# Start-up of the attention mixer: PE warm-up matmuls, reordered first loads and splits, and a term order for the fp32r product groups

A Trainium2 kernel in Tile, reviewed for correctness before it was run.

## The reference

~~~python
import math
import jax, jax.numpy as jnp
from jax import lax
import numpy as np
D_MODEL = 1024
BATCH = 1
SEQ = 512
DEPTH = 2
DEC_BATCH = 1
DEC_SEQ = 256
PAST_LEN = 128
N_MIXERS = 2
N_ATTN_LAYERS = (DEPTH + 1) // 2
N_CONV_LAYERS = DEPTH // 2
HEAD_DIM = 64
N_HEADS = D_MODEL // HEAD_DIM
N_KV_HEADS = N_HEADS // 4
Q_PER_KV = N_HEADS // N_KV_HEADS
WINDOW = 128
BLOCK = 128
N_BUCKETS = 32
MAX_DISTANCE = 128
CONV_WIDTH = 3
D_FF = 4 * D_MODEL
PLE_DIM = 256
EPS = 1e-6
NEG_INF = -1e30
kernel_name = "hybrid_swa_shortconv_encoder"
def rms_norm(x, g):
    xf = x.astype(jnp.float32)
    y = xf * lax.rsqrt(jnp.mean(xf * xf, axis=-1, keepdims=True) + EPS)
    return (y * g.astype(jnp.float32)).astype(x.dtype)
def t5_bucket(rel):
    half = N_BUCKETS // 2
    max_exact = half // 2
    ret = jnp.where(rel > 0, half, 0)
    n = jnp.abs(rel)
    nf = jnp.maximum(n, 1).astype(jnp.float32)
    large = max_exact + (jnp.log(nf / max_exact) / math.log(MAX_DISTANCE / max_exact)
                         * (half - max_exact)).astype(jnp.int32)
    large = jnp.minimum(large, half - 1)
    return ret + jnp.where(n < max_exact, n, large)
def band_geometry(rel_bias):
    rel = (jnp.arange(3 * BLOCK)[None, :] - BLOCK) - jnp.arange(BLOCK)[:, None]
    in_window = jnp.abs(rel) <= WINDOW
    bias = rel_bias[t5_bucket(rel)].astype(jnp.float32)
    bias = jnp.transpose(bias, (2, 0, 1)).reshape(N_KV_HEADS, Q_PER_KV, BLOCK, 3 * BLOCK)
    return bias, in_window
def window_attention(h, w_qkv, w_o, sink, band_bias, in_window):
    b, s, _ = h.shape
    nb = s // BLOCK
    qkv = h @ w_qkv
    nq = N_HEADS * HEAD_DIM
    nk = N_KV_HEADS * HEAD_DIM
    q = qkv[..., :nq].reshape(b, nb, BLOCK, N_KV_HEADS, Q_PER_KV, HEAD_DIM)
    k = qkv[..., nq:nq + nk].reshape(b, s, N_KV_HEADS, HEAD_DIM)
    v = qkv[..., nq + nk:].reshape(b, s, N_KV_HEADS, HEAD_DIM)
    pad = ((0, 0), (BLOCK, BLOCK), (0, 0), (0, 0))
    kp = jnp.pad(k, pad)
    vp = jnp.pad(v, pad)
    sink_logit = sink.astype(jnp.float32).reshape(1, N_KV_HEADS, Q_PER_KV, 1, 1)
    scale = HEAD_DIM ** -0.5
    def block_fn(n):
        qb = lax.dynamic_index_in_dim(q, n, axis=1, keepdims=False)
        kb = lax.dynamic_slice_in_dim(kp, n * BLOCK, 3 * BLOCK, axis=1)
        vb = lax.dynamic_slice_in_dim(vp, n * BLOCK, 3 * BLOCK, axis=1)
        key_pos = n * BLOCK - BLOCK + jnp.arange(3 * BLOCK)
        valid = in_window & ((key_pos >= 0) & (key_pos < s))[None, :]
        logits = jnp.einsum('bqgrd,bkgd->bgrqk', qb, kb,
                            preferred_element_type=jnp.float32) * scale + band_bias
        logits = jnp.where(valid, logits, NEG_INF)
        m = jnp.maximum(jnp.max(logits, axis=-1, keepdims=True), sink_logit)
        pexp = jnp.exp(logits - m)
        denom = jnp.sum(pexp, axis=-1, keepdims=True) + jnp.exp(sink_logit - m)
        probs = (pexp / denom).astype(vb.dtype)
        return jnp.einsum('bgrqk,bkgd->bqgrd', probs, vb)
    out = lax.map(block_fn, jnp.arange(nb))
    out = jnp.moveaxis(out, 0, 1).reshape(b, s, nq)
    return out @ w_o
def short_conv(h, w_in, conv_w, w_out):
    s = h.shape[1]
    b_gate, c_gate, u = jnp.split(h @ w_in, 3, axis=-1)
    z = c_gate * u
    half = CONV_WIDTH // 2
    zp = jnp.pad(z, ((0, 0), (half, half), (0, 0)))
    conv = zp[:, 0:s] * conv_w[0]
    for t in range(1, CONV_WIDTH):
        conv = conv + zp[:, t:t + s] * conv_w[t]
    return (b_gate * conv) @ w_out
def trunk(x, p, rel_bias, attn_w_qkv, attn_w_o, attn_sink, conv_w_in, conv_w, conv_w_out,
          mlp_w_up, mlp_w_down, ple_w_gate, ple_w_proj, norm_mix, norm_mlp, norm_ple, final_norm):
    band_bias, in_window = band_geometry(rel_bias)
    for i in range(DEPTH):
        j = i // N_MIXERS
        h = rms_norm(x, norm_mix[i])
        if i % N_MIXERS == 0:
            x = x + window_attention(h, attn_w_qkv[j], attn_w_o[j], attn_sink[j], band_bias, in_window)
        else:
            x = x + short_conv(h, conv_w_in[j], conv_w[j], conv_w_out[j])
        h = rms_norm(x, norm_mlp[i])
        x = x + jnp.square(jax.nn.relu(h @ mlp_w_up[i])) @ mlp_w_down[i]
        gate = jax.nn.sigmoid(rms_norm(x, norm_ple[i]) @ ple_w_gate[i])
        x = x + (p[i] @ ple_w_proj[i]) * gate
    return rms_norm(x, final_norm)
def setup_inputs(seed: int = 0) -> dict:
    key = jax.random.key(seed)
    ks = jax.random.split(key, 20)
    f32 = jnp.float32
    D = D_MODEL
    qkv_w = (N_HEADS + 2 * N_KV_HEADS) * HEAD_DIM
    def nrm(k, shape, scale):
        return jax.random.normal(k, shape, f32) * scale
    return {
        "x_prompt": nrm(ks[0], (BATCH, SEQ, D), 1.0),
        "x_sample": nrm(ks[1], (DEC_BATCH, DEC_SEQ, D), 1.0),
        "p_prompt": nrm(ks[2], (DEPTH, BATCH, SEQ, PLE_DIM), 1.0),
        "p_sample": nrm(ks[3], (DEPTH, DEC_BATCH, DEC_SEQ, PLE_DIM), 1.0),
        "rel_bias": nrm(ks[4], (N_BUCKETS, N_HEADS), 0.3),
        "attn_w_qkv": nrm(ks[5], (N_ATTN_LAYERS, D, qkv_w), D ** -0.5),
        "attn_w_o": nrm(ks[6], (N_ATTN_LAYERS, N_HEADS * HEAD_DIM, D), (N_HEADS * HEAD_DIM) ** -0.5),
        "attn_sink": nrm(ks[7], (N_ATTN_LAYERS, N_HEADS), 0.5),
        "conv_w_in": nrm(ks[8], (N_CONV_LAYERS, D, 3 * D), D ** -0.5),
        "conv_w": nrm(ks[9], (N_CONV_LAYERS, CONV_WIDTH, D), CONV_WIDTH ** -0.5),
        "conv_w_out": nrm(ks[10], (N_CONV_LAYERS, D, D), D ** -0.5),
        "mlp_w_up": nrm(ks[11], (DEPTH, D, D_FF), D ** -0.5),
        "mlp_w_down": nrm(ks[12], (DEPTH, D_FF, D), D_FF ** -0.5),
        "ple_w_gate": nrm(ks[13], (DEPTH, D, D), D ** -0.5),
        "ple_w_proj": nrm(ks[14], (DEPTH, PLE_DIM, D), PLE_DIM ** -0.5),
        "norm_mix": 1.0 + nrm(ks[15], (DEPTH, D), 0.05),
        "norm_mlp": 1.0 + nrm(ks[16], (DEPTH, D), 0.05),
        "norm_ple": 1.0 + nrm(ks[17], (DEPTH, D), 0.05),
        "final_norm": 1.0 + nrm(ks[18], (D,), 0.05),
    }
def reference(x_prompt, x_sample, p_prompt, p_sample, rel_bias, attn_w_qkv, attn_w_o, attn_sink,
              conv_w_in, conv_w, conv_w_out, mlp_w_up, mlp_w_down, ple_w_gate, ple_w_proj,
              norm_mix, norm_mlp, norm_ple, final_norm):
    y_prompt = trunk(x_prompt, p_prompt, rel_bias, attn_w_qkv, attn_w_o, attn_sink, conv_w_in, conv_w,
                     conv_w_out, mlp_w_up, mlp_w_down, ple_w_gate, ple_w_proj,
                     norm_mix, norm_mlp, norm_ple, final_norm)
    y_sample = trunk(x_sample, p_sample, rel_bias, attn_w_qkv, attn_w_o, attn_sink, conv_w_in, conv_w,
                     conv_w_out, mlp_w_up, mlp_w_down, ple_w_gate, ple_w_proj,
                     norm_mix, norm_mlp, norm_ple, final_norm)
    return (y_prompt, y_sample)
_drawn_inputs = setup_inputs
def setup_inputs(seed=0):
    import zlib
    import numpy as np
    out = dict(_drawn_inputs(seed))
    spreads = {}
    factors = {'attn_sink': 54.835, 'norm_ple': 6.243}
    for name, (base, spread) in spreads.items():
        noise = np.random.default_rng([zlib.crc32(name.encode()), seed]).standard_normal(out[name].shape)
        drawn = base * np.exp(spread * noise) if base else spread * noise
        out[name] = __import__('jax').numpy.asarray(drawn.astype(out[name].dtype))
    for name, factor in factors.items():
        out[name] = (out[name] * factor).astype(out[name].dtype)
    return out
~~~

## The kernel before

This version passed the check below.

Parts that the change does not touch are left out, as marked.

~~~python
import itertools
from contextlib import ExitStack
import numpy as np
import concourse.bass as bass
import concourse.tile as tile
from concourse import mybir
from concourse._compat import with_exitstack
from concourse.masks import make_identity
F32 = mybir.dt.float32
F32R = mybir.dt.float32r
AF = mybir.ActivationFunctionType
ALU = mybir.AluOpType
PSUM = bass.MemoryType.PSUM
DRAM = bass.MemoryType.DRAM
P = 128
D = 1024
KB = D // P
SEQS = (512, 256)
T = sum(SEQS)
HEADS, KV, HD = 16, 4, 64
REP = HEADS // KV
FF = 4096
EPS = 1e-6
NEG = -1e30
CH = 1024
BM, BO, BT, BL = 1, 1, 2, 5
NA = 1
FG = 4
NG = FF // (FG * P)
H = T // 2
SKEW = 511
ROWS = 32
EXP_LN = "natural_log_exp_and_others"
BACC = dict(dynamic_dma_scratch_size=512)
@with_exitstack
def trunk_kernel(ctx: ExitStack, tc: tile.TileContext, a: dict, out: bass.AP):
    nc = tc.nc
    act, dve, pe = nc.scalar, nc.vector, nc.tensor
    const = ctx.enter_context(tc.tile_pool(name="const", bufs=1))
    main = ctx.enter_context(tc.tile_pool(name="main", bufs=1))
    slots = ctx.enter_context(tc.tile_pool(name="slots", bufs=1))
    wp = ctx.enter_context(tc.tile_pool(name="wp", bufs=2))
    stat = ctx.enter_context(tc.tile_pool(name="stat", bufs=1))
    dram = ctx.enter_context(tc.tile_pool(name="dram", bufs=1, space=DRAM))
    pair_of_banks = ctx.enter_context(tc.tile_pool(name="psB", bufs=2, space=PSUM))
    act.preload_act_table_set(EXP_LN)
    tmp, turn, shift = None, 0, 2
    vec = const.tile([P, 7 * KB + 3 * KB], F32, name="vec")
    def gain(i, m):
        return vec[:, i * KB + m : i * KB + m + 1]
    def tap(t, m):
        return vec[:, (7 + t) * KB + m : (7 + t) * KB + m + 1]
    sink = const.tile([P, HEADS], F32, name="sink")
    ident = const.tile([P, P], F32, name="ident")
    make_identity(nc, ident[:])
    ones32 = const.tile([P, P], F32, name="ones32")
    dve.memset(ones32[:], 1.0)
    ones = const.tile([P, P], F32R, name="ones")
    dve.tensor_copy(ones[:], ones32[:])
    eps = const.tile([P, 1], F32, name="eps")
    dve.memset(eps[:], EPS)
    def split(hi, lo, src):
        first = act.activation(hi, src, AF.Copy)
        dve.tensor_tensor(lo, src, hi.bitcast(F32), ALU.subtract)
        return first.ins
    def fetch(src):
        raw = wp.tile([P, CH], F32, name="wraw", bufs=3)
        nc.sync.dma_start(raw[:, : src.shape[1]], src)
        return raw
    def weight(src, n, raw=None, tag="w"):
        m = CH if src is None else src.shape[1]
        if raw is None:
            raw = fetch(src)
        pool, bufs = (wp, 2) if tag == "w" else (more, 1)
        hi, lo = (pool.tile([P, CH], F32R, tag=f"{tag}{p}", name=f"{tag}{p}", bufs=bufs) for p in ("hi", "lo"))
        split(hi[:, :m], lo[:, :m], raw[:, :m])
        return blocks(hi[:, :m], n), blocks(lo[:, :m], n)
    BANKS = {"A": 4, "C": 2, "B": 2}
    def bank(tag, name):
        pool = pair_of_banks if tag == "B" else psum
        return pool.tile([P, 512], F32, tag=tag, name=name, bufs=BANKS[tag])
    def fresh(name="mm", n=1, tag=None):
        nonlocal shift
        if tag is None:
            shift += 1
            tag = "ACAB"[shift % 4]
        return bank(tag, name) if n == 1 else [bank(tag, name) for _ in range(n)]
    def both(name="mm", tag=None):
        return [t[:, :H] for t in fresh(name, 2, tag)]
    def pieces(ps):
        return [(t, H * i, H * i + H) for i, t in enumerate(ps)]
    def group2(ps, terms, first=True, last=True):
        n = len(terms)
        for i, (wh, wl, xh, xl) in enumerate(terms):
            for j, (w, x) in enumerate(((wh, xh), (wh, xl), (wl, xh))):
                for t, o, e in pieces(ps):
                    pe.matmul(t, lhsT=w, rhs=x[:, o:e], start=first and i == 0 and j == 0, stop=last and i == n - 1 and j == 2)
    def group(ps, terms, tokens=T):
        n = len(terms)
        for i, (wh, wl, xh, xl) in enumerate(terms):
            for j, (w, x) in enumerate(((wh, xh), (wh, xl), (wl, xh))):
                for o in range(0, tokens, 512):
                    e = min(o + 512, tokens)
                    pe.matmul(
                        ps[:, o:e],
                        lhsT=w,
                        rhs=x[:, o:e],
                        start=i == 0 and j == 0,
                        stop=i == n - 1 and j == 2,
                    )
    more = None
    def slot(i, name, dt=F32R, n=T):
        return (slots if i < 32 else more).tile([P, n], dt, tag=f"S{i}", name=name)
    def big(name, dt=F32):
        nonlocal turn
        if more is None:
            return tmp.tile([P, T], dt, tag="t", name=name)
        turn += 1
        return tmp.tile([P, T], dt, tag=f"q{turn % 6}", name=name, bufs=1)
    def terms_of(w, xs, col=0):
        hi, lo = w
        c = slice(col, col + P)
        return [(wh[:, c], wl[:, c], xh, xl) for wh, wl, xh, xl in zip(hi, lo, *xs)]
    def blocks(t, n):
        m = t.shape[1] // n
        return [t[:, i * m : (i + 1) * m] for i in range(n)]
    class Norm:
        n = T
        def __init__(self, i, name, places, acc, rstd=None):
            self.i, self.name, self.places, self.rplace = i, name, places, rstd
            self.xs = [], []
            self.acc = slot(acc, f"acc_{name}", F32)[:, : self.n]
        def block(self, m, xb):
            g = gain(self.i, m)
            hi, lo = (slot(self.places[8 * p + m], f"xs_{self.name}") for p in range(2))
            self.xs[0].append(hi[:])
            self.xs[1].append(lo[:])
            act.activation(hi[:], xb, AF.Copy, scale=g)
            dve.scalar_tensor_tensor(lo[:], xb, g, hi[:].bitcast(F32), ALU.mult, ALU.subtract)
            self.square(m, xb)
        def square(self, m, xb):
            if not self.begun:
                self.begun = True
                act.activation(self.acc, xb, AF.Square)
            else:
                sq = self.temp("sq")
                act.activation(sq, xb, AF.Square)
                dve.tensor_tensor(self.acc, self.acc, sq, ALU.add)
        def temp(self, name, dt=F32):
            if more is not None:
                return big(name, dt)[:, : self.n]
            return tmp.tile([P, T], dt, tag="n", name=name, bufs=3)[:, : self.n]
        aside = temp
# ... lines 154 to 163 left out
        def sum_squares(self, psum, also=None, parts=None, tag=None):
            n = self.n
            ah, al = parts or self.acc_parts()
            terms = [(ones, ah), (ones, al)]
            if also is not None:
                sq = self.temp("sq")
                dve.tensor_tensor(sq, also, also, ALU.mult)
                terms.append((ones32, sq))
            if more is None:
                t = psum.tile([P, 1024], F32, tag="mm", name="ss")
# ... lines 174 to 176 left out
            for t, o, e in out:
                for i, (w, z) in enumerate(terms):
                    pe.matmul(t, lhsT=w[:], rhs=z[:, o:e], start=i == 0, stop=i == len(terms) - 1)
            return out
        def rstd(self, psum, ss=None):
            for step in self.rstd_steps(psum, ss):
                step()
            return self.r
        def rstd_steps(self, psum, ss=None):
# ... lines 186 to 199 left out
            def result():
                if self.rplace is None:
                    self.r = stat.tile([P, n], F32, tag="rstd", name=f"rstd_{self.name}")[:]
# ... lines 203 to 207 left out
    class Norm7(Norm):
# ... lines 209 to 213 left out
        def place(self):
            return slot(self.free.pop(0), "xs7")
        def aside(self, name, dt=F32):
            if name in self.spare:
                return slot(self.spare[name], name, dt)[:]
            return self.temp(name, dt)
        def plain_block(self, m, xb):
            g = gain(self.i, m)
            if m < KB // 2:
                for j, t in enumerate((self.place(), slot(self.x12.pop(0), "x12"))):
                    src = xb[:, j * H : j * H + H]
                    hi, lo = t[:, :H], t[:, H:]
# ... lines 226 to 228 left out
            else:
                hi, lo = self.place(), self.place()
                act.activation(hi[:], xb, AF.Copy, scale=g)
                dve.scalar_tensor_tensor(lo[:], xb, g, hi[:].bitcast(F32), ALU.mult, ALU.subtract)
                for j, k in enumerate(("x21", "x22")):
                    self.xs[k][m - KB // 2] = hi[:, j * H : j * H + H], lo[:, j * H : j * H + H]
        def block(self, m, xb):
# ... lines 236 to 239 left out
        def copied(self, *ms):
            self.q = getattr(self, "q", [])
            for m in ms:
                q = big("q")
                act.activation(q[:], x(m), AF.Copy, scale=gain(self.i, m))
                self.q.append(q)
            if len(self.q) == 2:
                (q1, q2), self.q = self.q, []
                return Sums(q1, q2, [self.free.pop(0) for _ in range(4)], self.xs, m % (KB // 2))
    class Sums:
        def __init__(self, q1, q2, places, xs, m):
            self.q1, self.q2, self.places, self.xs, self.m = q1, q2, places, xs, m
        def keep(self, t, names):
            for j, k in enumerate(names):
                self.xs[k][self.m] = tuple(p[:, j * H : j * H + H] for p in t)
        def t13(self):
# ... lines 256 to 302 left out
    class Weights7:
        def __init__(self, src1, src2, plain=False):
            self.plain = plain
            self.raw = [fetch(src1), fetch(src2)]
            self.src = src1, src2
            self.w, self.parts, self.due = {}, {}, set()
            if not plain:
                self.s = [more.tile([P, CH], F32, tag=f"sum{i}", name="sum", bufs=1) for i in range(2)]
        def sums32(self):
            (r1, r2), a = self.raw, self.s[0]
            dve.tensor_tensor(a[:, :512], r1[:, :512], r2[:, :512], ALU.add)
            dve.tensor_tensor(a[:, 512:], a[:, :512], r2[:, 512:], ALU.add)
        def sums14(self):
            (r1, r2), (a, b) = self.raw, self.s
            dve.tensor_tensor(b[:, :512], r2[:, :512], r2[:, 512:], ALU.add)
            dve.tensor_tensor(b[:, 512:], r1[:, 512:], a[:, 512:], ALU.add)
        def high(self, group):
            self.due.add(group)
            names = self.GROUPS[group]
            if group in ("s32", "s14"):
                src = self.s[group == "s14"][:]
            else:
                src = self.raw[group != "direct"][:, CH - 512 * len(names) :]
            n = len(names) * 512
            if group == "s32" or (self.plain and group == "direct"):
                tag = "z"
            else:
                tag = "v" if group == "w22" else None
            if tag is None:
                hi, lo = (wp.tile([P, CH], F32R, name=f"w{p}", bufs=2) for p in ("hi", "lo"))
            else:
                hi, lo = (more.tile([P, n], F32R, tag=f"{tag}{p}", name=f"{tag}{p}", bufs=1) for p in ("hi", "lo"))
            act.activation(hi[:], src, AF.Copy)
            self.parts[group] = hi, lo, src
            for i, k in enumerate(names):
                c = slice(512 * i, 512 * i + 512)
                self.w[k] = hi[:, c], lo[:, c]
        def added(self, group):
            self.high(group)
            self.due.remove(group)
            hi, lo, _ = self.parts[group]
            act.activation(lo[:], hi[:].bitcast(F32), AF.Copy, scale=-1.0)
            src = self.src[group != "direct"]
            nc.gpsimd.dma_start(lo[:], src[:, src.shape[1] - lo.shape[1] :], accum_op=ALU.add)
        def low(self, group):
            if group not in self.due:
                return
            self.due.remove(group)
            hi, lo, src = self.parts[group]
            dve.tensor_tensor(lo[:], src, hi[:].bitcast(F32), ALU.subtract)
        def split(self, group):
            if group not in self.parts:
                self.high(group)
            self.low(group)
        GROUPS = {
            "direct": ("w11", "w12"),
            "second": ("w21", "w22"),
            "s32": ("s3", "s2"),
            "s14": ("s1", "s4"),
            "w22": ("w22",),
        }
    def product7(ps, w, key, xs, start, step=P, col=0):
        hi, lo = w.w[key]
        rhs = xs[QS7[key]]
        ks = [(slice(step * i + col, step * i + col + P), rhs[i]) for i in range(512 // step)]
        terms = [(hi[:, c], p) for c, ps_ in ks for p in ps_] + [(lo[:, c], ps_[0]) for c, ps_ in ks]
        for i, (a, b) in enumerate(terms):
            pe.matmul(ps, lhsT=a, rhs=b, start=start and i == 0, stop=i == len(terms) - 1, skip_group_check=True)
    pj = [dram.tile([KB, P, T], F32, name=f"pj{l}") for l in range(2)]
    def mixer_attention():
        s1, s2 = ExitStack(), ExitStack()
        psum = s2.enter_context(tc.tile_pool(name="psK", bufs=3, space=PSUM))
        nonlocal tmp
        ap = s1.enter_context(tc.tile_pool(name="attn", bufs=2))
        tmp = s1.enter_context(tc.tile_pool(name="tmpA", bufs=3))
        KHI, KLO, QS = (0, 1, 4, 8), (2, 3, 5, 9), (6, 7, 14, 15, 10, 11, 12, 13)
        khh, kll, qst = {}, {}, {}
        def pair(j, name, dt=F32):
            return main.tile([P, 2, T], dt, tag=f"x{j}", name=name)
        x = [pair(j, "x_in") for j in range(KB // 2)]
        def xin(m):
            return x[m // 2][:, m % 2, :]
        ET = mybir.EngineType
        order = {ET.Activation, ET.PE, ET.DVE, ET.SP}
        norm = Norm(0, "mix0", range(16, 32), 0)
        xs = norm.xs
        split_products = False
        def products(terms):
            if not split_products:
                ps = psum.tile([P, 1024], F32, tag="mm", name="mm")
                group(ps, terms)
                yield ps[:, :T], 0, T
                return
            o = 0
            for i, n in enumerate(SEQS):
                ps = psum.tile([P, 512], F32, tag=f"mm{i}", name="mm", bufs=BM)
                group(ps, [(wh, wl, xh[:, o : o + n], xl[:, o : o + n]) for wh, wl, xh, xl in terms], n)
                yield ps[:, :n], o, o + n
                o += n
        def step(l, m, w, part, tag, vector):
            if tag == "L":
                t = ap.tile([P, T], F32, tag="L", name="pjs", bufs=BL)
            else:
                t = big("pjs")
            for ps, o, e in products(terms_of(w, part, col=m % 4 * P)):
                if vector:
                    dve.tensor_copy(t[:, o:e], ps)
                else:
                    act.activation(t[:, o:e], ps, AF.Copy)
            nc.sync.dma_start(pj[l][m], t[:])
        with tc.manual_schedule(engines=order):
            w0 = wp.tile([P, CH], F32, name="wraw", bufs=3)
            p0 = []
            for k in range(2):
                c = slice(512 * k, 512 * k + 512)
                nc.sync.dma_start(w0[:, c], a["proj"][0, 0, :, c])
                t = big("p")
                nc.sync.dma_start(t[:], a["p"][0, :, k, :])
                p0.append(t)
            w1 = fetch(a["proj"][0, 1])
            nc.sync.dma_start(vec[:], a["vec"][:])
            for m in range(KB):
                nc.sync.dma_start(xin(m), a["x"][m])
            wk = fetch(a["w_k"][0])
            rb = ap.tile([32, HEADS], F32, name="rb", bufs=1)
            nc.sync.dma_start(rb[:], a["rel_bias"][:])
            oh = ap.tile([32, 512], F32, tag="bias", name="oh", bufs=4)
            nc.sync.dma_start(oh[:], a["onehot"][:])
            mk = ap.tile([HEADS, 512], F32, tag="bias", name="mk", bufs=4)
            nc.sync.dma_start(mk[:], a["mask"][:].broadcast_to([HEADS, 512]))
            nc.sync.dma_start(sink[:], a["sink"][:].broadcast_to([P, HEADS]))
            hi = wp.tile([P, CH], F32R, name="whi", bufs=2)
            lo = wp.tile([P, CH], F32R, name="wlo", bufs=2)
            part0 = [], []
            for k in range(2):
                c = slice(512 * k, 512 * k + 512)
                split(hi[:, c], lo[:, c], w0[:, c])
                ph, pl = slot(10 + k, "p0h"), slot(12 + k, "p0l")
                split(ph[:], pl[:], p0[k][:])
                part0[0].append(ph[:])
                part0[1].append(pl[:])
            w0 = blocks(hi[:], 2), blocks(lo[:], 2)
            w1 = weight(None, 2, raw=w1)
            for i in range(KB):
                step(0, i, (w0, w1)[i // 4], part0, "L", i % 2)
                norm.block(i, xin(i))
                if i == 3:
                    wk = weight(None, KB, raw=wk)
                    wq = [fetch(a["w_q"][0])]
            bp = bank("B", "bp")
            pe.matmul(bp[:HEADS, :], lhsT=rb[:], rhs=oh[:], start=True, stop=True)
            brow = tmp.tile([HEADS, 512], F32, tag="t", name="brow")
            dve.tensor_tensor(brow[:], bp[:HEADS, :], mk[:], ALU.add)
            kps = list(products(terms_of(wk, xs)))
            wq[0] = weight(None, KB, raw=wq[0])
            ss = norm.sum_squares(psum)
        with s1:
            rawv = [fetch(a["w_v"][:, :T])]
            wq.append(fetch(a["w_q"][1]))
            skew = dram.tile([HEADS, (ROWS + 1) * SKEW], F32, name="skew")
            nc.sync.dma_start(
                skew[:, : ROWS * SKEW].rearrange("h (i m) -> h i m", i=ROWS),
                brow[:, None, :SKEW].broadcast_to([HEADS, ROWS, SKEW]),
            )
            rawv += [fetch(a["w_v"][:, o : min(o + T, 2 * CH)]) for o in (T, 2 * T)]
            r = norm.rstd(psum, ss=ss)
            def keys(c, kps):
                t = big("kt")
                for ps, o, e in kps:
                    dve.tensor_tensor(t[:, o:e], ps, r[:, o:e], ALU.mult)
                hi = big("kh", F32R)
                lo = big("kl", F32R)
                split(hi[:], lo[:], t[:])
                for j in range(2):
                    g = 2 * c + j
                    khh[g], kll[g] = slot(KHI[g], "khh"), slot(KLO[g], "kll")
                    for dst, part in ((khh[g], hi), (kll[g], lo)):
                        for i in range(2):
                            nc.sync.dma_start(
                                dst[64 * i : 64 * i + 64, :].bitcast(F32),
                                part[64 * j : 64 * j + 64, :].bitcast(F32),
                            )
            def queries(c):
                w = wq[0] if c == 0 else weight(a["w_q"][c], KB, raw=wq[1] if c == 1 else None)
                t = big("qt")
                for ps, o, e in products(terms_of(w, xs)):
                    dve.scalar_tensor_tensor(t[:, o:e], ps, HD**-0.5, r[:, o:e], ALU.mult, ALU.mult)
                hi = big("qh", F32R)
                lo = big("ql", F32R)
                split(hi[:], lo[:], t[:])
                for j in range(2):
                    h = 2 * c + j
                    qst[h] = slot(QS[h % 8], "q")
                    for i, part in enumerate((hi, lo)):
                        nc.sync.dma_start(
                            qst[h][64 * i : 64 * i + 64, :].bitcast(F32),
                            part[64 * j : 64 * j + 64, :].bitcast(F32),
                        )
            rc = ap.tile([P, T // P], F32, name="rc", bufs=1)
            rt = bank("B", "rt")
            for n in range(T // P):
                pe.transpose(rt[:, n : n + 1], r[0:1, n * P : (n + 1) * P], ident[0:1, 0:1])
            dve.tensor_copy(rc[:], rt[:, : T // P])
            keys(0, kps)
            vv = ap.tile([P, T // P, KV, 2, HD], F32R, name="vv", bufs=1)
            wv = [], []
            for i, raw in enumerate(rawv):
                m = min(T, 2 * CH - i * T)
                hi, lo = slot((4, 8, 10)[i], "wvh"), slot((5, 9, 11)[i], "wvl")
                split(hi[:, :m], lo[:, :m], raw[:, :m])
                for parts, t in zip(wv, (hi, lo)):
                    parts += blocks(t[:, :m], m // 256)
            def values(n):
                ps = bank("B", "vp")
                for k in range(KB):
                    xh, xl = (xs[i][k][:, n * P : (n + 1) * P] for i in range(2))
                    wh, wl = wv[0][k], wv[1][k]
                    pe.matmul(ps[:, :256], lhsT=xh, rhs=wh, start=k == 0, stop=False)
                    pe.matmul(ps[:, :256], lhsT=xh, rhs=wl, start=False, stop=False)
                    pe.matmul(ps[:, :256], lhsT=xl, rhs=wh, start=False, stop=k == KB - 1)
                src = ps[:, :256].rearrange("p (g d) -> p g d", g=KV)
                hi, lo = vv[:, n, :, 0, :], vv[:, n, :, 1, :]
# ... lines 525 to 531 left out
            psum = s1.enter_context(tc.tile_pool(name="psA", bufs=BM, space=PSUM))
# ... lines 533 to 536 left out
            def bands(g):
                for hp in range(2):
                    b = ap.tile([P, 2, 384], F32, name="bias", bufs=4)
# ... lines 540 to 549 left out
            def third():
                return psum.tile([P, 512], F32, tag="S", name="S", bufs=1)
            def attend(g):
# ... lines 553 to 558 left out
                for s in SEQS:
                    hi_blk = lo_blk + s // P
                    for n in range(lo_blk, hi_blk):
                        k0, k1 = max(n - 1, lo_blk), min(n + 1, hi_blk - 1)
                        nk = k1 - k0 + 1
                        w = nk * P
                        j0 = (k0 - n + 1) * P
                        mx = ap.tile([P, REP], F32, name="mx")
                        lg = []
                        for hp in range(2):
                            L = ap.tile([P, 2, 384], F32, tag="L", name="L", bufs=BL)
                            for j in range(2):
                                h = REP * g + 2 * hp + j
                                S = third() if scores % 3 == 1 else bank("B", "S")
                                scores += 1
                                q = qst[h][:, n * P : (n + 1) * P]
                                pe.matmul(S[:, :w], lhsT=q, rhs=khh[g][:, k0 * P : k0 * P + w], start=True, stop=False)
                                pe.matmul(S[:, :w], lhsT=q, rhs=kll[g][:, k0 * P : k0 * P + w], start=False, stop=True)
                                dve.tensor_tensor_reduce(
                                    L[:, j, :w],
# ... lines 579 to 585 left out
                                )
                            lg.append(L)
                        hs = slice(REP * g, REP * g + REP)
                        nm = ap.tile([P, REP], F32, name="nm")
                        dve.tensor_scalar(nm[:], mx[:], -1.0, None, ALU.mult)
                        es = ap.tile([P, REP], F32, name="es")
                        dve.tensor_tensor(es[:], sink[:, hs], mx[:], ALU.subtract)
                        act.activation(es[:], es[:], AF.Exp)
                        sm = ap.tile([P, REP], F32, name="sm")
# ... lines 595 to 605 left out
                        O = psum.tile([P, 512], F32, tag="O", name="O", bufs=BO)
                        for b in range(nk):
                            pt = psum.tile([P, 512], F32, tag="PT", name="pt", bufs=BT)
                            for h in range(REP):
                                pe.transpose(
                                    pt[:, h * P : (h + 1) * P],
                                    lg[h // 2][:, h % 2, b * P : (b + 1) * P],
# ... lines 613 to 615 left out
                            ph = ap.tile([P, 512], F32R, name="ph", bufs=2)
                            pl = ap.tile([P, 512], F32R, name="pl", bufs=2)
                            act.activation(ph[:], pt[:], AF.Copy)
                            dve.tensor_tensor(pl[:], pt[:], ph[:].bitcast(F32), ALU.subtract)
                            pe.matmul(O[:], lhsT=v, rhs=ph[:], start=b == 0, stop=False)
                            pe.matmul(O[:], lhsT=v, rhs=pl[:], start=False, stop=b == nk - 1)
                        ot = ap.tile([64, 512], F32, name="ot", bufs=1)
                        act.activation(ot[:], O[64:128, :], AF.Copy)
# ... lines 624 to 631 left out
            def split_heads(g):
                for i in range(2):
                    hi, lo = (slot(2 * p + i if g == 0 else 16 + 8 * p + 2 * g + i, "aos") for p in range(2))
                    split(hi[:], lo[:], heads[g][:, i, :])
                    aos[0].append(hi[:])
                    aos[1].append(lo[:])
            def output_part(m, w, col=0):
                for ps, o, e in products(terms_of(w, aos, col=col)):
                    dve.tensor_tensor(xa[m][:, o:e], xa[m][:, o:e], ps, ALU.add)
            def load_part(m0):
                for m in range(m0, m0 + 4):
                    xa[m] = slot((24, 25, 16, 17, 4, 5, 6, 7)[m], "xa", F32)
                    nc.sync.dma_start(xa[m][:], a["x"][m])
            def first_output():
                load_part(0)
                for j in range(2):
                    w = weight(a["w_o0"][j], 4)
                    for i in range(2):
                        output_part(2 * j + i, w, i * P)
            def second_output():
                split_heads(2)
                load_part(4)
                for m in range(4, KB):
                    output_part(m, weight(a["w_o1"][m - 4], 6))
            def keys1():
                keys(1, products(terms_of(weight(a["w_k"][1], KB), xs)))
            projw = []
            def projected(n):
                if n == 0:
                    projw.append(weight(a["proj"][1, 0], 2))
                for m in range(2 * n, 2 * n + 2):
                    step(1, m, projw[0], part1, "t", False)
            part1 = [], []
            def inputs1():
                ps = [pair(2 + p, "p1", F32R) for p in range(2)]
                for k in range(2):
                    t = fetch(a["p"][1, :, k, :])
                    split(ps[0][:, k, :], ps[1][:, k, :], t[:, :T])
                    for p in range(2):
                        part1[p].append(ps[p][:, k, :])
            beside = {
                (0, 5): (inputs1, keys1),
# ... lines 674 to 688 left out
    psum = ctx.enter_context(tc.tile_pool(name="ps", bufs=8, space=PSUM))
    more = ctx.enter_context(tc.tile_pool(name="more", bufs=1))
    tmp = ctx.enter_context(tc.tile_pool(name="tmpB", bufs=1))
    pairs = [main.tile([P, 2, T], F32, tag=f"x{j}", name="x") for j in range(KB // 2)]
# ... lines 693 to 698 left out
    ET = mybir.EngineType
    PAIRED = [m + i for m in range(KB // 2) for i in (0, KB // 2)]
    def project_add(w, src, norm, first):
        def product(i, wt):
            ps = both()
            ts = terms_of(wt, src)
            group2(ps, [ts[k] for k in (*PAIRED[:6], *PAIRED[:5:-1])])
            return ps
        def weights(i):
            return weight(w[PAIRED[i]], KB)
        def block(i, ps):
            m = PAIRED[i]
# ... lines 711 to 718 left out
        with tc.manual_schedule(engines={ET.Activation, ET.PE, ET.DVE}):
# ... lines 720 to 743 left out
            norm.plain_block(m, x(m))
            sq = big("sq")
            act.activation(sq[:], x(m), AF.Square)
            sums = norm.copied(m)
# ... lines 748 to 760 left out
    PLAIN = 2, 2
    def weave(*chains):
        for steps in itertools.zip_longest(*chains):
            for step in steps:
                if step:
                    step()
    def second_inputs(places):
        part = [], []
        ws = []
        def behind(i):
            if i < 2:
                raw = fetch(a["p"][1, :, i, :])
                hi, lo = (slot(places[2 * i + p], "p1") for p in range(2))
                split(hi[:], lo[:], raw[:, :T])
                part[0].append(hi[:])
                part[1].append(lo[:])
            elif i == 3:
                ws.append(weight(a["proj"][1, 1], 2))
            elif i == 5:
                ws.append(up_chunk(0, 0))
        def product(m):
            ps = both("pj", "ABCA"[m])
            group2(ps, terms_of(ws[0], part, col=m * P))
            return ps
        return behind, product, ws
    def first_head(norm):
        behind, product, ws = second_inputs(xs0[24:])
        w = [weight(a["w_o0"][2], 4)] * 2
        w2 = weight(a["w_o2"], 2, tag="z")
        def output(m):
            ps = both()
            if m < KB // 2:
                group2(ps, terms_of(w[m], [p[4:] for p in aos], col=m % 2 * P))
            else:
                group2(ps, terms_of(w2, [p[6:] for p in aos], col=(m - 4) * P))
            return ps
        order = [m ^ KB // 2 for m in PAIRED]
        for i, m in enumerate(order[:6]):
            if i == 1:
                w += [weight(a["w_o0"][3], 4)] * 2
            ps = output(m)
            add(m, ps, xa[m])
# ... lines 803 to 805 left out
    def first_tail(norm, places, output, product, ws):
        pjs = []
        def copied(m):
            t = slot(places[m], "pjs", F32)
            for f, o, e in pieces(pjs[m]):
                act.activation(t[:, o:e], f, AF.Copy)
            nc.sync.dma_start(pj[1][KB // 2 + m], t[:])
        norm.ready = True
        c = ws[1]
# ... lines 815 to 842 left out
    def mlp(l, norm, nxt, w, places, early, product=None, begun=None):
# ... lines 844 to 850 left out
        def squared(t):
            act.activation(t[:], t[:], AF.Square)
        def acts_of(u, y1, y2, rest):
            own = places[7 * (u % 2) : 7 * (u % 2) + 7]
            e = Acts(y1, y2, own, groups[u // 2], u % 2)
            if u < 2 * NG - 2:
                return [
                    lambda: squared(rest),
                    lambda: e.highx(0),
                    lambda: (e.highx(1), e.lowx(0), e.lowx(1), e.t13()),
# ... lines 861 to 866 left out
            def whole(i, q):
                hi, lo = slot(own[2 * i], "act"), slot(own[2 * i + 1], "act")
                split(hi[:], lo[:], q[:])
                groups[u // 2].setdefault("whole", {})[u % 2, i] = hi[:], lo[:]
            return [lambda: squared(rest), lambda: whole(1, y2), lambda: whole(0, y1)]
        def late(n=1):
            for _ in range(n):
                if pend:
                    pend.pop(0)()
        def plain_block(ps, i, w, ks=range(KB)):
            for k in ks:
                m, h = PAIRED[k] % (KB // 2), PAIRED[k] // (KB // 2)
                c = slice(P * m, P * m + P)
                hi, lo = w.w[f"w{i + 1}{h + 1}"]
                for j, (wt, part) in enumerate(((hi, 0), (hi, 1), (lo, 0))):
                    for o in range(2):
                        pe.matmul(
                            ps[o],
                            lhsT=wt[:, c],
                            rhs=xs[f"x{h + 1}{1 + o}"][m][part],
                            start=k == 0 and j == 0,
                            stop=k == KB - 1 and j == 2,
# ... lines 889 to 1094 left out
        def down(g, h, w, make, then):
            xg = groups[g]
            top, low = ([x(4 * h + 2 * i + s) for s in range(2)] for i in range(2))
            def products(ts, key, start):
                for s, t in enumerate(ts):
                    product7(t, w, key, xg, start, 2 * P, s * P)
# ... lines 1101 to 1199 left out
    def ple(norm, nxt):
        def place(m):
            return more.tile([P, CH], F32, tag=("sum0", "sum1", "zhi")[PAIRED.index(m) % 3], name="pr", bufs=1)
# ... lines 1203 to 1281 left out
    def last_ple(norm, full, rest, prs, ys, finals):
# ... lines 1283 to 1310 left out
        outs = [more.tile([P, CH], F32, tag=tag, name="o", bufs=1) for tag in ("sum0", "sum1", "zhi", "zlo")]
# ... lines 1312 to 1341 left out
        ET = mybir.EngineType
# ... lines 1343 to 1399 left out
    def mixer_conv(norm, w, v, norm_parts, held, finals, places, nxt):
        xs = norm.xs
        s0, s1 = SEQS
        Z = T + 3
# ... lines 1404 to 1553 left out
        ET = mybir.EngineType
# ... lines 1555 to 1613 left out
def _layout(i):
    c = np.ascontiguousarray
    f = {k: np.asarray(v) for k, v in i.items()}
    def cols(w):
        k, m = w.shape
        return c(w.reshape(k // P, P, m // P, P).transpose(2, 1, 0, 3).reshape(m // P, P, k))
    def rows(w, n, step):
        k, m = w.shape
        g = k // (n * P)
# ... lines 1623 to 1654 left out
def kernel(**inputs):
# ... lines 1656 to 1659 left out
    for name, v in _layout(inputs).items():
        arrays[f"in_{name}"] = v
        args[name] = nc.dram_tensor(f"in_{name}", v.shape, mybir.dt.from_np(v.dtype), kind="ExternalInput").ap()
    out = nc.dram_tensor("out", (KB, P, T), F32, kind="ExternalOutput").ap()
# ... lines 1664 to 1670 left out
~~~

## The change

The change shortens the head of the kernel. While the first DMAs are in flight, nine bf16 matmuls on a constant tile keep the PE array busy so that its clock is already released when real work arrives. The first projection weights are loaded and split in two column ranges so that output block 0 can start early. `group` takes an optional term order, so products whose operands are ready first are issued first. The split of `w1` moves behind the first two blocks.

~~~diff
--- before.py
+++ after.py
@@ -29,8 +29,9 @@
 NG = FF // (FG * P)
 H = T // 2
 SKEW = 511
 ROWS = 32
+WARM = 9
 EXP_LN = "natural_log_exp_and_others"
 BACC = dict(dynamic_dma_scratch_size=512)
 @with_exitstack
 def trunk_kernel(ctx: ExitStack, tc: tile.TileContext, a: dict, out: bass.AP):
@@ -52,8 +53,11 @@
         return vec[:, (7 + t) * KB + m : (7 + t) * KB + m + 1]
     sink = const.tile([P, HEADS], F32, name="sink")
     ident = const.tile([P, P], F32, name="ident")
     make_identity(nc, ident[:])
+    busy = wp.tile([P, CH], F32R, name="whi", bufs=2)
+    busy = busy[:, :256].bitcast(mybir.dt.bfloat16)
+    dve.memset(busy, 1.0)
     ones32 = const.tile([P, P], F32, name="ones32")
     dve.memset(ones32[:], 1.0)
     ones = const.tile([P, P], F32R, name="ones")
     dve.tensor_copy(ones[:], ones32[:])
@@ -94,21 +98,16 @@
         for i, (wh, wl, xh, xl) in enumerate(terms):
             for j, (w, x) in enumerate(((wh, xh), (wh, xl), (wl, xh))):
                 for t, o, e in pieces(ps):
                     pe.matmul(t, lhsT=w, rhs=x[:, o:e], start=first and i == 0 and j == 0, stop=last and i == n - 1 and j == 2)
-    def group(ps, terms, tokens=T):
-        n = len(terms)
-        for i, (wh, wl, xh, xl) in enumerate(terms):
-            for j, (w, x) in enumerate(((wh, xh), (wh, xl), (wl, xh))):
-                for o in range(0, tokens, 512):
-                    e = min(o + 512, tokens)
-                    pe.matmul(
-                        ps[:, o:e],
-                        lhsT=w,
-                        rhs=x[:, o:e],
-                        start=i == 0 and j == 0,
-                        stop=i == n - 1 and j == 2,
-                    )
+    def group(ps, terms, tokens=T, order=None):
+        order = order or [(i, j) for i in range(len(terms)) for j in range(3)]
+        for n, (i, j) in enumerate(order):
+            wh, wl, xh, xl = terms[i]
+            w, x = ((wh, xh), (wh, xl), (wl, xh))[j]
+            for o in range(0, tokens, 512):
+                e = min(o + 512, tokens)
+                pe.matmul(ps[:, o:e], lhsT=w, rhs=x[:, o:e], start=n == 0, stop=n == len(order) - 1)
     more = None
     def slot(i, name, dt=F32R, n=T):
         return (slots if i < 32 else more).tile([P, n], dt, tag=f"S{i}", name=name)
     def big(name, dt=F32):
@@ -386,43 +385,50 @@
         order = {ET.Activation, ET.PE, ET.DVE, ET.SP}
         norm = Norm(0, "mix0", range(16, 32), 0)
         xs = norm.xs
         split_products = False
-        def products(terms):
+        def products(terms, order=None):
             if not split_products:
                 ps = psum.tile([P, 1024], F32, tag="mm", name="mm")
-                group(ps, terms)
+                group(ps, terms, order=order)
                 yield ps[:, :T], 0, T
                 return
             o = 0
             for i, n in enumerate(SEQS):
                 ps = psum.tile([P, 512], F32, tag=f"mm{i}", name="mm", bufs=BM)
                 group(ps, [(wh, wl, xh[:, o : o + n], xl[:, o : o + n]) for wh, wl, xh, xl in terms], n)
                 yield ps[:, :n], o, o + n
                 o += n
-        def step(l, m, w, part, tag, vector):
+        def step(l, m, w, part, tag, vector, order=None):
             if tag == "L":
                 t = ap.tile([P, T], F32, tag="L", name="pjs", bufs=BL)
             else:
                 t = big("pjs")
-            for ps, o, e in products(terms_of(w, part, col=m % 4 * P)):
+            for ps, o, e in products(terms_of(w, part, col=m % 4 * P), order):
                 if vector:
                     dve.tensor_copy(t[:, o:e], ps)
                 else:
                     act.activation(t[:, o:e], ps, AF.Copy)
             nc.sync.dma_start(pj[l][m], t[:])
         with tc.manual_schedule(engines=order):
+            warm = bank("B", "warm")
+            for i in range(WARM):
+                pe.matmul(warm[:], lhsT=busy[:, :P], rhs=busy, start=i == 0, stop=i == WARM - 1)
             w0 = wp.tile([P, CH], F32, name="wraw", bufs=3)
-            p0 = []
-            for k in range(2):
-                c = slice(512 * k, 512 * k + 512)
-                nc.sync.dma_start(w0[:, c], a["proj"][0, 0, :, c])
-                t = big("p")
-                nc.sync.dma_start(t[:], a["p"][0, :, k, :])
-                p0.append(t)
+            others = [slice(512 * k + P, 512 * k + 512) for k in range(2)]
+            def columns(t, c):
+                return t.rearrange("p (k n) -> p k n", k=2)[:, :, c]
+            for o, e in ((0, P), (P, 512)):
+                if o:
+                    p0 = [big("p") for _ in range(2)]
+                    nc.sync.dma_start(p0[0][:], a["p"][0, :, 0, :])
+                    nc.sync.dma_start(p0[1][:], a["p"][0, :, 1, :])
+                nc.sync.dma_start(columns(w0[:], slice(o, e)), columns(a["proj"][0, 0], slice(o, e)))
+            nc.sync.dma_start(vec[:], a["vec"][:])
+            nc.sync.dma_start(xin(0), a["x"][0])
+            nc.sync.dma_start(xin(1), a["x"][1])
             w1 = fetch(a["proj"][0, 1])
-            nc.sync.dma_start(vec[:], a["vec"][:])
-            for m in range(KB):
+            for m in range(2, KB):
                 nc.sync.dma_start(xin(m), a["x"][m])
             wk = fetch(a["w_k"][0])
             rb = ap.tile([32, HEADS], F32, name="rb", bufs=1)
             nc.sync.dma_start(rb[:], a["rel_bias"][:])
@@ -433,20 +439,25 @@
             nc.sync.dma_start(sink[:], a["sink"][:].broadcast_to([P, HEADS]))
             hi = wp.tile([P, CH], F32R, name="whi", bufs=2)
             lo = wp.tile([P, CH], F32R, name="wlo", bufs=2)
             part0 = [], []
+            split(*(columns(t[:], slice(0, P)) for t in (hi, lo, w0)))
             for k in range(2):
-                c = slice(512 * k, 512 * k + 512)
-                split(hi[:, c], lo[:, c], w0[:, c])
                 ph, pl = slot(10 + k, "p0h"), slot(12 + k, "p0l")
-                split(ph[:], pl[:], p0[k][:])
+                for c in (slice(0, 512), slice(512, T)):
+                    split(ph[:, c], pl[:, c], p0[k][:, c])
                 part0[0].append(ph[:])
                 part0[1].append(pl[:])
+            for c in others:
+                split(hi[:, c], lo[:, c], w0[:, c])
             w0 = blocks(hi[:], 2), blocks(lo[:], 2)
-            w1 = weight(None, 2, raw=w1)
+            first = [(i, j) for i in range(2) for j in (0, 2, 1)]
+            rest = [(i, j) for j in range(2) for i in range(2)] + [(0, 2), (1, 2)]
             for i in range(KB):
-                step(0, i, (w0, w1)[i // 4], part0, "L", i % 2)
+                step(0, i, w0 if i < 4 else w1, part0, "L", i % 2, rest if i else first)
                 norm.block(i, xin(i))
+                if i == 1:
+                    w1 = weight(None, 2, raw=w1)
                 if i == 3:
                     wk = weight(None, KB, raw=wk)
                     wq = [fetch(a["w_q"][0])]
             bp = bank("B", "bp")
~~~

## The check

The check is the build for the chip, then a run in the instruction-level simulator with its race detector on. The run must end, and the outputs must be finite and agree with the reference within bounds. The ways it can end:

A. it passes
B. a data race: two accesses to the same memory (SBUF, PSUM or DRAM) that nothing orders, a PSUM bank conflict among them
C. a semaphore race: a wait that different increments can meet, or an increment or clear that is not ordered with a wait and can change what the wait sees
D. deadlock or hang: instructions wait on each other for ever, whether the build finds the cycle, the simulator stops, or the run times out
E. NaN or inf turns up in an output or on the way
F. wrong values: finite, but they differ from the reference by more than the check allows
G. a read of memory that was never written or still holds another tile's data, or an access out of bounds
H. the build refuses the kernel: no space, an operand or instruction that the hardware rules do not allow, or a check of the builder such as low-precision accumulation
I. the chip stops the program with an error

## The review, before the run

**Slots of `whi` (bufs=2).** This is the riskiest buffer, because `busy` borrows one of its slots.
- `busy` is first written by `dve.memset(busy, 1.0)`, ahead of the mixer, so the order is busy, `hi` of w0, w1, wk, wq[0].
- w1 needs the slot of `busy`. Its readers are the nine warm matmuls, which come first on PE.
- wk needs the slot of w0's `hi`. Its last reader is `step(0, 3, ...)`, and `wk = weight(...)` follows that step under `if i == 3`.
- wq[0] needs w1's slot, whose last reader is step 7. Its `weight` comes after the loop and after the key products.
- `wlo` keeps its old order: w0, w1, wk. No cycle is found with ACT, PE, DVE and SP in program order.

**Slots of `wraw` (bufs=3).** The order is still w0, w1, wk, wq[0]. wq[0] reuses w0's slot after all splits of w0, which lie before the loop. Moving w1's split to `i == 1` keeps its raw slot longer, but the next fetch takes w0's slot, not w1's.

**PSUM.** `warm` is one [128, 512] fp32 tile, exactly one bank, in tag "B". psK takes 3 × 2 banks and "B" takes 2, so all 8 are used as before. The nine matmuls form one group with start on the first and stop on the last. Nobody reads `warm`. `bp` takes the other slot, and `rt` reuses this one after earlier PE work. The values would be at most 9 × 128 = 1152, finite.

**Warm operands.** 256 fp32r columns viewed as bf16 give 512 columns. The memset covers all 512, `lhsT=busy[:, :P]` is 128 wide and `rhs=busy` is 512 wide. Only those 1024 bytes per partition are written, and only those are read. A later tile in the slot is written through `split` before it is read, with hi written as fp32r. The size-changing `bitcast` is the one call with no counterpart in the visible old code. It deserves the least trust, and a refusal there would be a build error.

**Coverage of w0.** `columns` views 1024 columns as [P, 2, 512]. The two DMAs write 0:128 and 128:512 of each half, so together all 1024. The first split covers 0:128 and 512:640. `others` covers 128:512 and 640:1024. Step 0 reads `col=0` only, and steps 1–3 come after the `others` splits. Strided SBUF patterns keep partitions in dim 0, and the innermost run is contiguous. The two DMAs interleave in address range but do not overlap; a conservative tracker would only add a wait.

**Coverage of p0.** The chunks 0:512 and 512:768 cover T = 768. `big("p")` twice uses two of the three "t" slots, as before.

**Term order.** `terms_of` yields two terms here. `first` is (0,0),(0,2),(0,1),(1,0),(1,2),(1,1). `rest` is (0,0),(1,0),(0,1),(1,1),(0,2),(1,2). Both list all six products once. `start=n == 0` fires once for each bank (columns 0:512 and 512:768), and stop fires on the last. The default order reproduces the old one for keys and queries. The split path ignores `order`, but `step(1, ...)` passes none.

**Names.** The parameter `order` in `products` and `step` shadows the engine set only inside those functions, so `manual_schedule(engines=order)` still sees the set. `w0 if i < 4 else w1` meets w1 as blocks from i = 4, since it was split at i = 1.

**SP order.** vec, x0 and x1 now precede w1, and every consumer has its load issued earlier. The pj stores come after all initial loads, as before. x2 to x7 are still loaded before their blocks.

**Space.** No new SBUF tag is added, so a tight budget is unaffected.

**Numerics.** Only the order of fp32 accumulation changes, which is far below any reasonable bound.

Chances: A 87, B 2, C 1, D 2, E 1, F 1, G 1, H 5, I 0.
Forecast: A.

## The result

The version passed the check. It also gave the right result on a Trainium2 chip.

## Which parts matter

Each of these was run through the same check:

- the change without its part at lines 414 to 449 (from `w0 = wp.tile([P, CH], F32, name="wraw", bufs=3)`) of the kernel before: passed the check

## Why

Three places could have broken; the code orders each of them.

**The borrowed `whi` slot.** The tag has two slots. The first writes come in the order `busy`, w0's `hi`, w1's `hi`, wk's `hi`, wq[0]'s `hi`. Calling the slots 0 and 1 and taking them in turn, the tiles get 0, 1, 0, 1, 0.
- Only the nine warm matmuls read `busy`. They stand first on PE and need nothing but `dve.memset(busy, 1.0)`. So w1's split (`if i == 1`) can always get slot 0.
- Steps 0 to 3 read w0's `hi`, and wk's split follows step 3.
- Steps 4 to 7 read w1, and `wq[0] = weight(None, KB, raw=wq[0])` follows the loop.

The "mm" tag does not close a cycle either. With three slots, step 3 takes the slot of step 0. That slot is freed by step 0's ACT copy, which stands before wk's split on ACT.

Two slips would have closed a cycle (not run).
- Suppose the warm matmuls stood after the loop. On ACT, wk's split would find both slots held, by `busy` and by w1's `hi`, which step 7 reads. On PE the warm matmuls would stand behind step 7, which waits for step 4's copy, and that copy is behind the split on ACT.
- Suppose w1's split and then wk's both stood before the loop. wk's would wait on ACT for step 3's matmuls. Step 3 would wait for step 0's copy, which is behind that split on ACT.

**The split of w0 in column ranges.** `columns` makes [P, 2, 512] of 1024 columns. The two loads and the splits use 0:128 and 128:512 of each half, or 0:128, 512:640, 128:512 and 640:1024 in all. That covers everything once. Step 0 uses `col=0` and reads only the first range. The `others` splits are emitted before the loop, so steps 1 to 3 find the rest written. Leaving out one of the `others` would have made step 1 read columns never written (not run).

**The term order.** `first` and `rest` each name six pairs, which are all pairs of two terms and three products. `start=n == 0` opens the group, and `stop=n == len(order) - 1` closes it. Columns 0:512 and 512:768 lie in different banks, so each bank gets exactly one start. The old stop test, `i == n - 1 and j == 2`, would have fitted neither the end of `first`, which is (1, 1), nor any order ending elsewhere. The new test follows the position. `w1` is turned into blocks at `i == 1`, before `w0 if i < 4 else w1` first picks it.

**PSUM.** psK holds 3 × 2 banks and tag "B" holds 2. `warm` takes one "B" slot, `bp` the other, and `rt` then reuses the first. Nobody reads `warm`, and `bp` and `rt` begin with their own start.

**What the runs decide.** The full change passed and was right on a chip. Without the part at lines 414 to 449, the change also passed. The printed range does not make plain whether the nine warm matmuls, inserted directly before line 414, went with it. So that run shows that `dve.memset(busy, 1.0)` and the new `group`, in its default order, work with the old loads and the old place of w1's split. The pass also settles that the build takes the fp32r view as bf16.

The runs do not show the reordered loads without the warm-up, how near any variant stands to a fault, or whether the change saves time.

## On a chip

The result says that the output on a Trainium2 chip was right, so what stays open is speed. The Trainium skill's "TensorE: Matmul & The Clock Gate" gives a free-running window of about 3.4 µs before the clock is released. Nine cold matmuls of 512 columns, at 426.7 ns each, take about 3.8 µs, so the point of release can vary from run to run, and nothing shown measures it.

## The review in hindsight

The forecast was right. The step that decided it was listing the `whi` users in order of first write, pairing each new tile with the last reader of the slot it takes, and finding that reader earlier on PE every time. The column coverage of w0 and the six pairs of `first` and `rest` were also counted out in full.

One step was thin. "No cycle is found with ACT, PE, DVE and SP in program order" rests on the `whi` and `wlo` slots alone. wk's split on ACT waits for step 3's matmuls, and these need the "mm" slot of step 0, which an ACT copy frees. The review counted psK's banks but did not walk that chain. It holds because the copy stands before the split.

The largest doubt, the size-changing `bitcast`, was a fair one from the code shown. The build accepted it.

## What to carry to other kernels

When a warm-up or filler tile borrows a slot from a tag, it can shift the later tiles of that tag by one slot. Write the sequence out again, and for each tile check that the last reader of the slot's former holder stands earlier and waits for nothing behind the new writer, PSUM slots included. When a load or split is cut into column ranges, add the ranges up and match each consumer to the ranges written before it. When the term order of an accumulation becomes a parameter, tie start and stop to the position in the order.
